# A change to a kernel

A Trainium2 kernel in raw Bass. Each change is traced through the code before it is run; then its result is given, and at the end why.

## The inputs

From the reference program:

~~~python
D_MODEL = 1024
BATCH = 1
SEQ = 512
DEPTH = 1
DEC_BATCH = 8
DEC_SEQ = 1
PAST_LEN = 4096
PAGE_SIZE = 128
RET_HEADS = 4
RET_DK = 128
RET_DV = 128
RET_WIDTH = RET_HEADS * RET_DV
SSD_HEADS = 8
SSD_HEAD_DIM = 64
SSD_WIDTH = SSD_HEADS * SSD_HEAD_DIM
SSD_GROUPS = 2
SSD_STATE = 128
CONV_WIDTH = 4
CONV_CH = SSD_WIDTH + 2 * SSD_GROUPS * SSD_STATE
MIX_WIDTH = RET_WIDTH + SSD_WIDTH
CHUNK = 128
MEM_TOKENS = 256
X_HEADS = 4
X_HEAD_DIM = D_MODEL // X_HEADS
D_FF = 2816
ROPE_BASE = 10000.0
EPS = 1e-6
Q_END = RET_HEADS * RET_DK
K_END = Q_END + RET_HEADS * RET_DK
V_END = K_END + RET_WIDTH
G_END = V_END + RET_WIDTH
Z_END = G_END + SSD_WIDTH
XBC_END = Z_END + CONV_CH
IN_PROJ_WIDTH = XBC_END + SSD_HEADS
kernel_name = 'hymba_retnet_ssd_macaron_memxattn_step'
~~~

## The kernel

This version passes the check below. Parts that the changes do not touch are left out, as marked.

~~~python
from contextlib import ExitStack
import numpy as np
import concourse.bass as bass
from concourse import mybir
F32 = mybir.dt.float32
F32R = mybir.dt.float32r
ALU = mybir.AluOpType
ACT = mybir.ActivationFunctionType
AX_X = mybir.AxisListType.X
P = 128
D = 1024
DT = D // P
SEQ = 512
NS = 8
T = NS + SEQ
# ... lines 16 to 24 left out
CH = 128
NCH = SEQ // CH
MEM = 256
MT = MEM // P
XH = 4
# ... lines 30 to 58 left out
NORM_LIST = [("ffn1", 8, T), ("mix", 8, T), ("mem", 8, MEM), ("ssd", 5, T), ("x", 8, T), ("ffn2", 8, T),
# ... lines 60 to 87 left out
def tables():
    half = 64
    inv = (10000.0 ** (-np.arange(half) / half)).astype(np.float32)
    pos = np.concatenate([np.full(NS, 4096.0), np.arange(SEQ)]).astype(np.float32)
    ang = (inv[:, None] * pos[None, :]).astype(np.float32)
# ... lines 93 to 114 left out
def build(nc, A):
    ctx = ExitStack()
    with ctx:
# ... lines 118 to 167 left out
        q_t, att_p, oa_lo = region("q", HT4, [("q_t", [P, HR, T])], [("att_p", [P, 2, XH * MEM])],
# ... lines 169 to 173 left out
        g_t, ret_lo, pick_q_hi, qr_hi, att_0 = region("g", HT4, [("g_t", [P, HR, T])],
# ... lines 175 to 177 left out
                                                             [("att_0", [P, XH, SEQ])])
        z_t, ssd_lo, att_1 = region("z", HT4, [("z_t", [P, 4, T])], [("ssd_lo", [P, 4, T])],
                                    [("att_1", [P, XH, SEQ])])
        ret_s, c_ret, mem_t, mem_k, ob_lo = region("h", HT4,
                                            [("ret_s", [P, 2, HR * P]), ("c_ret", [P, 2 * HR * CH + HR])],
                                            [("mem_t", [P, 8, MEM])], [("mem_k", [P, 8, MEM])],
                                            [("ob_lo", [P, 4, T])])
        (v_t, ret_w, ret_k, ret_qd, rope, conv_in,
# ... lines 186 to 188 left out
         cache, s_rows, s_stat, y_out) = region("scratch", 6528,
                         [("v_t", [P, NCH, HR * P]), ("ret_w", [P, HR * CH]), ("ret_k", [P, HR * P]),
# ... lines 191 to 198 left out
                         [("cache", [P, 3, 2048]), ("s_rows", [NS * XH, MEM]), ("s_stat", [NS * XH, 4])],
# ... lines 200 to 215 left out
        decay = sb("decay", [P, 2, NCH * HS], F32, mix)
        att_s = sb("att_s", [P, 2, 3 * XH], F32, mix)
# ... lines 218 to 228 left out
        def m_tile(t, k):
            return flat(t)[:, k * MEM:(k + 1) * MEM]
# ... lines 231 to 235 left out
        pick_h = flat(x_hi)[0:LOW + HR, DT * MEM:DT * MEM + HR * P].rearrange("p (h c) -> p h c", h=HR)
        inv_parts = flat(x_lo)[0:LOW + HR, DT * MEM:DT * MEM + T]
        inv_hi, inv_lo = inv_parts[0:HR, :], inv_parts[LOW:LOW + HR, :]
        pick_r = flat(x_hi)[0:LOW + NS * XH, 0:NS * XH * P].rearrange("p (r c) -> p r c", r=NS * XH)
        sr = flat(x_lo)[0:LOW + NS * XH, 0:MEM]
# ... lines 241 to 362 left out
        def row_tiles(w):
            if w == MEM:
                return [(t * P, P, t * P) for t in range(MT)]
            return [(NS + c * CH, CH, c * CH) for c in range(NCH)] + [(0, NS, SEQ)]
# ... lines 367 to 381 left out
        def norm_diag_dve(name):
            root, inv, n = row_parts(name)
            r = NORM_AT[name]
            nc.vector.wait_ge(row_std_done, r + 1)
            nc.vector.reciprocal(inv, root).then_inc(row_inv_done, 1)
            nc.vector.wait_ge(row_inv_done, r + 1)
            nc.vector.tensor_tensor(diag[:, 0:n, :], ident.unsqueeze(1).to_broadcast([P, n, P]),
                                    inv.unsqueeze(2).to_broadcast([P, n, P]),
# ... lines 390 to 559 left out
        def v4(ap, n=HR):
            return ap.rearrange("p (h c) -> p h c", h=n)
# ... lines 562 to 591 left out
        def token_cols(t):
            return chunk(t) if t < NCH else slice(0, P)
# ... lines 594 to 617 left out
        def v_act():
# ... lines 619 to 626 left out
            for t in range(NCH):
# ... lines 628 to 631 left out
            for r in (0, 2 * LOW):
                ins = nc.scalar.activation(vs[r:r + NS, :], bank(4, rows=NS), ACT.Copy,
                                           scale=row_std[0:NS, 1, NCH:NCH + 1])
# ... lines 635 to 639 left out
        def v_dve():
# ... lines 641 to 646 left out
            do(nc.vector.tensor_tensor(heads(dt_x), heads(bank(5, NDT)),
                                       row_parts("mix")[1].unsqueeze(2).to_broadcast([P, TOKT, HS]), ALU.mult))
            do(nc.vector.tensor_tensor(heads(dt_x), heads(dt_x),
                                       dt_bias.unsqueeze(1).to_broadcast([P, TOKT, HS]), ALU.add))
# ... lines 651 to 653 left out
            nc.vector.scalar_tensor_tensor(out=vs[LOW:LOW + NS, :], in0=bank(4, rows=NS),
                                           scalar=row_std[0:NS, 1, NCH:NCH + 1], in1=f32(vs[0:NS, :]), op0=ALU.mult,
# ... lines 656 to 669 left out
            nc.vector.scalar_tensor_tensor(out=heads(a_dt), in0=heads(dt_r), scalar=-1.0,
                                           in1=a_exp[:, :].unsqueeze(1).to_broadcast([P, TOKT, HS]),
# ... lines 672 to 698 left out
        def ret_a_dve(c):
# ... lines 700 to 703 left out
            nc.vector.tensor_tensor(v4(ret_k[:, :]), v4(bank(5)),
                                    c_ret[:, RET_TABLES:RET_TABLES + HR].unsqueeze(2).to_broadcast([P, HR, P]),
                                    ALU.mult)
            nc.vector.tensor_tensor(v4(ret_qd[:, :]), q_t[:, :, chunk(c)], v4(c_ret[:, HR * CH:2 * HR * CH]),
# ... lines 708 to 719 left out
        def ret_b_act(c):
            nc.scalar.wait_ge(ret_b, c + 1)
            nc.scalar.activation(q_t[:, :, chunk(c)], v4(bank(6)), ACT.Copy).then_inc(ret_y, 1)
# ... lines 723 to 771 left out
        def conv_s_dve():
            do = own_v.do
            taps = xf[:, 0, 0:TAPS * 8 * NS]
            total = xf[:, 1, 0:8 * NS]
            do(nc.vector.tensor_tensor(taps.rearrange("p (x b) -> p x b", b=NS),
                                       conv_s[:, :, :].rearrange("p t (n b) -> p (t n) b", b=NS),
                                       small[:, 0:TAPS * 8].unsqueeze(2).to_broadcast([P, TAPS * 8, NS]), ALU.mult))
            do(nc.vector.tensor_reduce(total, taps.rearrange("p (t x) -> p x t", t=TAPS), AX_X, ALU.add))
            nc.vector.tensor_tensor(total.rearrange("p (n b) -> p n b", b=NS),
                                    total.rearrange("p (n b) -> p n b", b=NS),
                                    conv_b.unsqueeze(2).to_broadcast([P, 8, NS]), ALU.add).then_inc(conv_s_sum, 1)
# ... lines 783 to 789 left out
        def cum_pe():
            nc.tensor.wait_ge(dt_done, 1)
            nc.tensor.wait_ge(ret_w_done, NCH)
            nc.tensor.matmul(bank(4, NCH * HS), upper, a_dt[:, 0:NCH * HS], start=True, stop=True)
            nc.tensor.matmul(bank(4, NCH * HS, NCH * HS), ones, a_dt[:, 0:NCH * HS],
                             start=True, stop=True).then_inc(cum_raw, 1)
        def cum_dve():
            n = NCH * HS
# ... lines 798 to 802 left out
        def cum_act():
            nc.scalar.wait_ge(cum_diff, 1)
            nc.scalar.activation(decay[:, :, :], decay[:, :, :], ACT.Exp).then_inc(decay_done, 1)
            nc.scalar.activation(dt_e[0:NS, 0:HS], a_dt[0:NS, NCH * HS:TOKT * HS], ACT.Exp).then_inc(a_s_exp, 1)
        def ssd_a_pe(c):
            if c == 0:
                nc.tensor.wait_ge(xc_done, 8)
                nc.tensor.wait_ge(cum_diff, 1)
                nc.tensor.wait_ge(ret_y, NCH)
                nc.tensor.wait_ge(ret_s_done, NCH)
# ... lines 813 to 845 left out
        def ssd_a_dve(c):
# ... lines 847 to 850 left out
            nc.vector.tensor_tensor(v4(xdt[:, :], HS), v4(bank(4), HS),
                                    dt_r[:, heads].unsqueeze(2).to_broadcast([P, HS, HP]),
# ... lines 853 to 861 left out
            for g in range(SG):
                w = v4(ssd_l[:, g * 4 * CH:(g + 1) * 4 * CH], 4)
                ins = nc.vector.tensor_tensor(w, bank(5, CH, (SG + g) * CH).unsqueeze(1).to_broadcast([P, 4, CH]), w,
# ... lines 865 to 886 left out
        def ssd_pool(c):
            heads = slice(c * HS, (c + 1) * HS)
            nc.gpsimd.wait_ge(ea_done, c + 1)
            for g in range(SG):
                e = v4(ssd_e[:, g * 4 * CH:(g + 1) * 4 * CH], 4)
                ins = nc.gpsimd.tensor_tensor(e, e, cb[:, SG + g, chunk(c)].unsqueeze(1).to_broadcast([P, 4, CH]),
# ... lines 893 to 897 left out
            nc.gpsimd.tensor_tensor(v4(xdd[:, :], HS), v4(xdt[:, :], HS),
                                    decay[:, 0, heads].unsqueeze(2).to_broadcast([P, HS, HP]),
                                    ALU.mult).then_inc(xdd_done, 1)
            if c:
                nc.gpsimd.wait_ge(ssd_s_done, c)
                nc.gpsimd.tensor_tensor(v4(ssd_sd[:, :], HS), v4(ssd_s[:, :], HS),
                                        decay[:, 1, heads].unsqueeze(2).to_broadcast([P, HS, HP]),
                                        ALU.mult).then_inc(ssd_sd_done, 1)
            if c + 1 < NCH:
                au_pool(c + 1)
        def au_pool(c):
            if c == 0:
                nc.gpsimd.wait_ge(dt_done, 1)
                nc.gpsimd.wait_ge(ret_b, NCH)
            else:
                nc.gpsimd.wait_ge(ssd_a, c)
            nc.gpsimd.tensor_tensor(v4(ssd_au[:, :], HS), upper.unsqueeze(1).to_broadcast([P, HS, CH]),
                                    a_dt[:, c * HS:(c + 1) * HS].unsqueeze(2).to_broadcast([P, HS, CH]),
# ... lines 916 to 990 left out
        def smp_rows_pe():
            nc.tensor.wait_ge(ssd_y, NCH)
            nc.tensor.wait_ge(ssd_s_done, NCH)
# ... lines 994 to 1000 left out
        def decb_pe():
            nc.tensor.wait_ge(dm_done, 1)
            nc.tensor.wait_ge(lmat_raw, NCH)
# ... lines 1004 to 1016 left out
        def smp_rows_dve():
            nc.vector.wait_ge(smp_rows, 1)
            nc.vector.tensor_tensor(v4(y_rows, HS), v4(bank(5, rows=NS), HS),
                                    dt_r[0:NS, NCH * HS:TOKT * HS].unsqueeze(2).to_broadcast([NS, HS, HP]),
# ... lines 1021 to 1068 left out
        def masks_dve():
# ... lines 1070 to 1072 left out
            column = own_column.rearrange("p (a b) -> p a b", a=NS).unsqueeze(1)
            for out, source, n in ((q_mask, q_t[:, :, 0:NS], HR), (c_mask, cb[:, SG:2 * SG, 0:NS], SG)):
                ins = nc.vector.tensor_tensor(out.rearrange("p (h a b) -> p h a b", h=n, a=NS),
                                              source.unsqueeze(3).to_broadcast([P, n, NS, NS]),
                                              column.to_broadcast([P, n, NS, NS]), ALU.mult)
# ... lines 1078 to 1092 left out
        def rs_r_act():
            nc.scalar.wait_ge(y_back, 1)
            nc.scalar.wait_ge(masks_done, 1)
            nc.scalar.activation(q_t[:, :, 0:NS], v4(bank(6, HR * NS)), ACT.Copy).then_inc(rs_r, 1)
# ... lines 1097 to 1103 left out
        def spread_ones(out, rows, n):
            return nc.gpsimd.tensor_tensor(out, fold[0:rows, 0:n].unsqueeze(2).to_broadcast([rows, n, P]),
                                           ones[0:rows, :].unsqueeze(1).to_broadcast([rows, n, P]), ALU.mult)
        def smp_pool():
            def block(p):
# ... lines 1109 to 1115 left out
                nc.gpsimd.tensor_tensor(blocks_hi[:, p % 2, :].rearrange("p (b c) -> p b c", b=n),
                                        f32(source).unsqueeze(1).to_broadcast([R3, n, w]),
                                        own.unsqueeze(2).to_broadcast([R3, n, w]), ALU.mult).then_inc(block_done, 1)
# ... lines 1119 to 1131 left out
            def decay(p):
# ... lines 1133 to 1137 left out
                nc.gpsimd.tensor_tensor(piece, piece,
                                        decb[:, :].rearrange("p (b h) -> p b h", b=NS)[:, 4 * q:4 * q + 4,
                                                                                       4 * g:4 * g + 4]
                                        .unsqueeze(3).to_broadcast([P, 4, 4, HP]), ALU.mult).then_inc(state_decayed, 1)
            nc.gpsimd.wait_ge(vs_done, 1)
            nc.gpsimd.wait_ge(ssd_b, NCH)
            nc.gpsimd.wait_ge(a_s_exp, 1)
            nc.gpsimd.tensor_tensor(dm[:, :].rearrange("p (b h) -> p b h", b=NS),
                                    dt_e[0:NS, 0:HS].unsqueeze(1).to_broadcast([NS, NS, HS]),
                                    eye_s.unsqueeze(2).to_broadcast([NS, NS, HS]), ALU.mult).then_inc(dm_done, 1)
# ... lines 1148 to 1152 left out
            nc.gpsimd.wait_ge(ssd_s_done, NCH)
# ... lines 1154 to 1185 left out
        def gn_s_act():
            nc.scalar.wait_ge(gn_centred, HR + 1)
            nc.scalar.activation(q_t[:, :, 0:NS], v4(bank(6, HR * NS)), ACT.Copy)
            nc.scalar.activation(gn_s[:, :, 0:NS], v4(bank(6, HR * NS)), ACT.Square).then_inc(gn_squared, 1)
# ... lines 1190 to 1249 left out
        def gated_dve(n):
            if n == 0:
                nc.vector.wait_ge(gates_done, 8)
                nc.vector.wait_ge(ssd_y, NCH)
# ... lines 1254 to 1258 left out
        def gated_square_act(n):
# ... lines 1260 to 1263 left out
            else:
                ins = nc.scalar.activation(v4(sq[:, 0, 0:4 * NS]), cx[:, :, 0:NS], ACT.Square)
# ... lines 1266 to 1346 left out
        def xkv_pe():
# ... lines 1348 to 1352 left out
            gemm(W_XK, mem_tiles, x_lo_done, SPLIT0["mem"], width=MEM, after=after)
# ... lines 1354 to 1386 left out
        def xkv_dve():
# ... lines 1388 to 1390 left out
            ssd_b_dve(NCH - 1)
            nc.vector.wait_ge(rstd_done, NORM_AT["mem"] + 1)
            steps = slots("dve")
            for j in range(16):
                st = W_XK if j < 8 else W_XV
                ahead(unit_lo, st, (j % 8) // RING, j % RING)
                if j < 8:
                    nc.vector.wait_ge(unit_done, W_XK.u0 + j + 1)
                    nc.vector.wait_ge(x_lo_done, SPLIT0["mem"] + 8)
                    nc.vector.tensor_tensor(mem_k[:, j, :], bank(2 * (j % 2), MEM), rstd[:, 0:MEM],
# ... lines 1401 to 1424 left out
        inv_done = sem("inv_done")
        pr_done = sem("pr_done")
# ... lines 1427 to 1448 left out
        NROW = NS * XH
# ... lines 1450 to 1457 left out
        def q_rows_act(i):
# ... lines 1459 to 1463 left out
            nc.scalar.activation(qr_hi[0:NS, :], bank(4, MEM, rows=NS), ACT.Copy).then_inc(qr_hi_done, 1)
        def q_rows_dve(i):
            nc.vector.wait_ge(qr_hi_done, i + 1)
            nc.vector.tensor_tensor(qr_hi[LOW:LOW + NS, :], bank(4, MEM, rows=NS), f32(qr_hi[0:NS, :]),
                                    ALU.subtract).then_inc(qr_lo_done, 1)
        def q_spread_pe(i):
# ... lines 1470 to 1472 left out
            for b in range(NS):
                if i and b == 4:
                    nc.tensor.wait_ge(cache_used, 2 * i)
                out = ps[:, 4 * BANK + b * MEM:4 * BANK + (b + 1) * MEM]
                mm = nc.tensor.matmul(out, pick_q_hi[:, b, :], qr_hi[:, :], start=True, stop=True)
                if b % 4 == 3:
                    mm.then_inc(qb_done, 1)
        def s_scores_dve(i):
            for n in (2 * i, 2 * i + 1):
                nc.vector.wait_ge(cache_loaded[n % 3], 16 * (n // 3 + 1))
                nc.vector.wait_ge(qb_done, n + 1)
                for q in range(4):
                    b = 4 * (n % 2) + q
                    for m in range(MT):
                        keys, at = cache[:, n % 3, (q * MT + m) * MEM:(q * MT + m + 1) * MEM], m * NROW + b * XH + i
                        query = ps[:, 4 * BANK + b * MEM:4 * BANK + (b + 1) * MEM]
                        ins = nc.vector.tensor_tensor_reduce(keys, keys, query, 1.0, 0.0,
                                                             ALU.mult, ALU.add, att_c[:, 0, at:at + 1])
                ins.then_inc(cache_used, 1)
        def xq_pe():
            def after(j):
                if j >= 2:
                    (q_spread_pe if j % 2 else q_rows_pe)(j // 2 - 1)
            gemm(W_XQ, x_tiles, x_lo_done, SPLIT0["x"], after=after, norm="x")
        def xq_act():
            for j in range(8):
                ahead(unit_hi, W_XQ, j // RING, j % RING)
                if j >= 2 and j % 2 == 0:
                    q_rows_act(j // 2 - 1)
        def xq_dve():
            for j in range(8):
                nc.vector.wait_ge(unit_done, W_XQ.u0 + j + 1)
                nc.vector.tensor_tensor(two(qx(j)), tile_halves(2 * (j % 2)), two(rstd[:, :]),
                                        ALU.mult).then_inc(pair_free[j % 2], 1)
                ahead(unit_lo, W_XQ, j // RING, j % RING)
                if j >= 2:
                    (s_scores_dve if j % 2 else q_rows_dve)(j // 2 - 1)
        def picks_pool():
            nc.gpsimd.wait_ge(unit_done, W_OUT.u0 + 8)
            nc.gpsimd.memset(f32(qr_hi[:, :]), 0.0).then_inc(picks_made, 1)
            spread_ones(pick_q_hi[:, :, :], LOW + NS, NS).then_inc(picks_made, 1)
        def pick_rows_pool():
            nc.gpsimd.wait_ge(unit_done, W_XQ.u0 + 8)
            spread_ones(pick_r, LOW + NROW, NROW).then_inc(picks_made, 1)
        def score_pe(c):
            b = 2 * (c % 2)
            if c < 2:
                nc.tensor.wait_ge(pair_free[c], W_XO.freed)
            else:
                nc.tensor.wait_ge(ex_done, c - 1)
            if c == 0:
                nc.tensor.wait_ge(pair_free[1], W_XO.freed)
            for i in range(XH):
                out = ps[:, b * BANK + i * MEM:b * BANK + (i + 1) * MEM]
                for d in range(2):
                    mm = nc.tensor.matmul(out, qx(2 * i + d)[:, chunk(c)], mem_k[:, 2 * i + d, :],
                                          start=d == 0, stop=d == 1)
            mm.then_inc(sc_done, 1)
        def att_stats(c):
            return (att_s[:, c % 2, i * XH:(i + 1) * XH] for i in range(3))
        def softmax_dve(c):
            mx, total, inv = att_stats(c)
            b = 2 * (c % 2)
            nc.vector.wait_ge(sc_done, c + 1)
            own_v.do(nc.vector.tensor_reduce(mx, ps[:, b * BANK:(b + 2) * BANK].rearrange("p (i m) -> p i m", i=XH),
                                             AX_X, ALU.max))
            nc.vector.tensor_scalar(mx, mx, -X_SCALE, None, ALU.mult).then_inc(mx_done, 1)
        def softmax_act(c):
            mx, total, inv = att_stats(c)
            b = 2 * (c % 2)
            nc.scalar.wait_ge(mx_done, c + 1)
            if c >= 2:
                nc.scalar.wait_ge(pt_done, c - 1)
            for i in range(XH):
                ins = nc.scalar.activation(att_p[:, c % 2, i * MEM:(i + 1) * MEM],
                                           ps[:, b * BANK + i * MEM:b * BANK + (i + 1) * MEM], ACT.Exp,
                                           bias=mx[:, i:i + 1], scale=X_SCALE, accum_out=total[:, i:i + 1])
            ins.then_inc(ex_done, 1)
        def probs_dve(c):
            mx, total, inv = att_stats(c)
            nc.vector.wait_ge(ex_done, c + 1)
            nc.vector.reciprocal(inv, total).then_inc(inv_done, 1)
        def probs_act(c):
            mx, total, inv = att_stats(c)
            nc.scalar.wait_ge(inv_done, c + 1)
            for i in range(XH):
# ... lines 1559 to 1564 stand in the diff
                nc.tensor.wait_ge(cache_used, NS - 1)
            else:
                nc.tensor.wait_ge(at_done, c)
            for i in range(XH):
                for m in range(MT):
                    mm = nc.tensor.transpose(bank(4 + m, P, i * P), att_p[:, c % 2, i * MEM + m * P:i * MEM + (m + 1) * P],
                                             ident)
            mm.then_inc(pt_done, 1)
        def turned_act(c):
            nc.scalar.wait_ge(pt_done, c + 1)
            if c == 0:
                nc.scalar.wait_ge(qb_done, NS)
            for m, att in enumerate((att_0, att_1)):
                ins = nc.scalar.activation(att[:, :, c * CH:(c + 1) * CH], v4(bank(4 + m)), ACT.Copy)
            ins.then_inc(at_done, 1)
        O_BANKS = (0, 1, 4, 5)
        def o_pe(n):
            i, b = n // 2, O_BANKS[n % 4]
            if n == 0:
                nc.tensor.wait_ge(at_done, NCH)
            if n >= 4:
                nc.tensor.wait_ge(o_lo, n - 3)
            for m, att in enumerate((att_0, att_1)):
                mm = nc.tensor.matmul(bank(b), mem_v[:, m, n * P:(n + 1) * P], att[:, i, :],
                                      start=m == 0, stop=m == 1)
            mm.then_inc(o_done, 1)
        def o_act(n):
            nc.scalar.wait_ge(o_done, n + 1)
            nc.scalar.activation(o_tiles(n)[0][:, NS:T], bank(O_BANKS[n % 4]), ACT.Copy).then_inc(o_hi, 1)
        def o_dve(n):
            nc.vector.wait_ge(o_hi, n + 1)
            hi, lo = o_tiles(n)
            nc.vector.tensor_tensor(lo[:, NS:T], bank(O_BANKS[n % 4]), f32(hi[:, NS:T]), ALU.subtract).then_inc(o_lo, 1)
        def cache_pool():
            picks_pool()
# ... lines 1600 to 1605 stand in the diff
                    pick_rows_pool()
                nc.gpsimd.dma_start(cache[:, n % 3, :], A["cache"][n]).then_inc(cache_loaded[n % 3], 16)
        def s_softmax_pe():
            nc.tensor.wait_ge(cache_used, NS)
            for m in range(MT):
                mm = nc.tensor.transpose(bank(6, P, m * P, rows=NROW), att_c[:, 0, m * NROW:(m + 1) * NROW], ident)
            mm.then_inc(srow_done, 1)
        def s_max_dve():
            nc.vector.wait_ge(srow_done, 1)
            own_v.do(nc.vector.tensor_reduce(s_stat[:, 0:1], bank(6, MEM, rows=NROW), AX_X, ALU.max))
            nc.vector.tensor_scalar(s_stat[:, 0:1], s_stat[:, 0:1], -X_SCALE, None, ALU.mult).then_inc(smx_done, 1)
        def s_exp_act():
            nc.scalar.wait_ge(smx_done, 1)
            nc.scalar.activation(s_rows[:, :], bank(6, MEM, rows=NROW), ACT.Exp, bias=s_stat[:, 0:1], scale=X_SCALE,
                                 accum_out=s_stat[:, 1:2]).then_inc(sex_done, 1)
        def s_probs_dve():
            nc.vector.wait_ge(sex_done, 1)
            own_v.do(nc.vector.reciprocal(s_stat[:, 2:3], s_stat[:, 1:2]))
            nc.vector.tensor_scalar(s_rows[:, :], s_rows[:, :], s_stat[:, 2:3], None, ALU.mult).then_inc(spr_done, 1)
        def s_probs_act():
            nc.scalar.wait_ge(spr_done, 1)
            nc.scalar.wait_ge(unit_done, W_XQ.u0 + 8)
            nc.scalar.activation(sr[0:NROW, :], s_rows[:, :], ACT.Copy).then_inc(sr_hi_done, 1)
        def s_lo_dve():
            nc.vector.wait_ge(sr_hi_done, 1)
            nc.vector.tensor_tensor(sr[LOW:LOW + NROW, :], s_rows[:, :], f32(sr[0:NROW, :]), ALU.subtract).then_inc(sr_lo_done, 1)
        def s_spread_pe(b):
            if b == 0:
                nc.tensor.wait_ge(sr_lo_done, 1)
                nc.tensor.wait_ge(picks_made, 3)
            elif b == 1:
                nc.tensor.wait_ge(ex_done, NCH)
            else:
                nc.tensor.wait_ge(cache_used, NS + b - 1)
            for i in range(XH):
                at = (6 - 4 * (b % 2)) * BANK + i * MEM
                mm = nc.tensor.matmul(ps[:, at:at + MEM], pick_r[:, b * XH + i, :], sr, start=True, stop=True)
            mm.then_inc(ab_done, 1)
        def s_values_dve(b):
            n = NS + b
            nc.vector.wait_ge(cache_loaded[n % 3], 16 * (n // 3 + 1))
            nc.vector.wait_ge(ab_done, b + 1)
            for t in range(DT):
                values, at = cache[:, n % 3, t * MEM:(t + 1) * MEM], (6 - 4 * (b % 2)) * BANK + (t // 2) * MEM
                ins = nc.vector.tensor_tensor_reduce(values, values, ps[:, at:at + MEM], 1.0, 0.0, ALU.mult, ALU.add,
                                                     att_c[:, 1, t * NS + b:t * NS + b + 1])
            ins.then_inc(cache_used, 1)
        def so_act():
            nc.scalar.wait_ge(cache_used, 2 * NS)
            for a, hi in enumerate((oa_hi, ob_hi)):
                ins = nc.scalar.activation(hi[:, :, 0:NS], v4(att_c[:, 1, a * 4 * NS:(a + 1) * 4 * NS]), ACT.Copy)
            ins.then_inc(so_hi, 1)
        def so_dve():
            nc.vector.wait_ge(so_hi, 1)
            for a, (hi, lo) in enumerate(((oa_hi, oa_lo), (ob_hi, ob_lo))):
                ins = nc.vector.tensor_tensor(lo[:, :, 0:NS], v4(att_c[:, 1, a * 4 * NS:(a + 1) * 4 * NS]),
                                              f32(hi[:, :, 0:NS]), ALU.subtract)
            ins.then_inc(so_lo, 1)
        def att_pe():
            score_pe(0)
            q_rows_pe(XH - 1)
            score_pe(1)
            q_spread_pe(XH - 1)
            score_pe(2)
            s_softmax_pe()
            turn_pe(0)
            score_pe(3)
            turn_pe(1)
            s_spread_pe(0)
            turn_pe(2)
            s_spread_pe(1)
            turn_pe(3)
            for n in range(8):
                if n < 6:
                    s_spread_pe(n + 2)
                o_pe(n)
            nc.tensor.wait_ge(so_lo, 1)
        def att_act():
            softmax_act(0)
            q_rows_act(XH - 1)
            probs_act(0)
# ... lines 1687 to 1700 stand in the diff
            so_act()
            o_act(7)
        def att_dve():
            softmax_dve(0)
            q_rows_dve(XH - 1)
            probs_dve(0)
            softmax_dve(1)
            s_scores_dve(XH - 1)
            softmax_dve(2)
            s_max_dve()
            probs_dve(1)
            s_probs_dve()
            s_lo_dve()
            softmax_dve(3)
            probs_dve(2)
            s_values_dve(0)
            probs_dve(3)
            s_values_dve(1)
            for b in range(2, NS):
                s_values_dve(b)
                o_dve(b - 2)
            o_dve(NS - 2)
            so_dve()
            o_dve(NS - 1)
        def final_dve():
            norm_diag_dve("final")
            nc.vector.wait_ge(rstd_done, NORM_AT["final"] + 1)
            nc.vector.wait_ge(unit_done, UNITS)
            for k in range(DT):
                nc.vector.scalar_tensor_tensor(out=y_out[:, k, :], in0=h[:, k, :], scalar=gain("final", k),
                                               in1=rstd[:, :], op0=ALU.mult, op1=ALU.mult).then_inc(xf_done, 1)
        block = ctx.enter_context(nc.Block())
        def load_unit(v, j, src, cols, first=False):
            if not first:
                nc.sync.wait_ge(w_lo, v - RAW + 1)
            nc.sync.dma_start(w_raw[j % RAW][:, 0:cols], src).then_inc(w_loaded[j % RAW], 16)
        @block.sync
        def _(sp):
            sp.dma_start(gains[:, :], A["gains"]).then_inc(gains_loaded, 16)
            for name, st in STAGES.items():
                src = A["w_" + name]
                head = RAW if st.u0 == 0 else 0
                for n in range(head):
                    load_unit(n, n, src[n], st.cols, first=True)
                    if n == 0:
                        for q in range(4):
                            sp.dma_start(h[:, 2 * q:2 * q + 2, :], A["xT"][:, 2 * q:2 * q + 2, :]).then_inc(h_loaded[q], 16)
                    else:
                        sp.dma_start(square[:, :], A["c_square"]).then_inc(square_loaded, 16)
                with sp.Fori(head // 2, st.units // 2) as i:
                    for j in range(2):
                        load_unit(i * 2 + (st.u0 + j), (st.u0 + j) % 2,
                                  src[bass.ds(i * 2 + j, 1)].rearrange("o p c -> (o p) c"), st.cols)
            r = NORM_AT["final"]
            for k in range(0, DT, 2):
                sp.wait_ge(xf_done, MADE0["final"] + k + 2)
                sp.dma_start(A["o_y"][:, k:k + 2, :], y_out[:, k:k + 2, :]).then_inc(y_stored, 16)
            sp.wait_ge(y_stored, 16 * (DT // 2))
        @block.scalar
        def _(act):
            act.sem_inc(pair_free[0], 1)
            act.sem_inc(pair_free[1], 1)
            split_first(0)
            act.wait_ge(gains_loaded, 16)
            for n in range(DT):
                if n % 2 == 0:
                    act.wait_ge(h_loaded[n // 2], 16)
                gained_hi("ffn1", n, h[:, n, :], x_hi[:, n, :])
                norm_square("ffn1", n, h[:, n, :])
                if n in (3, 7):
                    split_first(1 + n // 4)
            act.wait_ge(square_loaded, 16)
            ffn_act("up1", "down1", "ffn1", "mix", 0)
            norm_of_h_act("mix")
            qk_act()
            v_act()
            xbc_act()
            gz_act()
            xkv_act()
            residual_act(W_OUT, "x")
# ... lines 1781 to 1828 left out
        def _(pool):
# ... lines 1830 to 1838 left out
            pool.wait_ge(ret_s_done, NCH)
            pool.dma_start(A["o_ret_p"], ret_s[:, (NCH - 1) % 2, :]).then_inc(ret_stored, 16)
# ... lines 1841 to 1843 left out
            for c in range(NCH):
# ... lines 1845 to 1865 left out
def lay_out(i):
# ... lines 1867 to 1895 left out
    keys = i["cache_mem_k"][0].reshape(2, 4, MT, P, XH, D // XH).transpose(4, 0, 3, 1, 2, 5).reshape(2 * XH, P, -1)
    values = i["cache_mem_v"][0].reshape(NS, MEM, DT, P).transpose(0, 3, 2, 1).reshape(NS, P, DT * MEM)
    a["cache"] = cat([keys, values], 0)
    return a
OUTS = {"o_y": (P, DT, T), "o_ret_p": (P, HR * P), "o_ssm_p": (P, HS * HP), "o_conv_p": (P, 8, TAPS - 1),
        "o_conv_s": (P, TAPS - 1, 8 * NS), "o_ret_s": (HR, P, NS * P), "o_ssm_s": (SG, P, NS * 4 * HP),
        "o_mem_k": (P, DT, MEM), "o_mem_v": (P, MT, D)}
def give(r):
    y = r["o_y"].transpose(2, 1, 0).reshape(T, D)
    return (y[NS:].reshape(1, SEQ, D), y[:NS].reshape(NS, 1, D),
# ... lines 1906 to 1908 left out
            r["o_mem_k"].transpose(2, 1, 0).reshape(1, 1, MEM, XH, D // XH),
            r["o_mem_v"].transpose(1, 0, 2).reshape(1, 1, MEM, XH, D // XH),
# ... lines 1911 to 1925 left out
~~~

## The check

Each version is built for the chip and then run in the instruction-level simulator with its race detector on. The run must end, and the outputs must be finite and agree with the reference within bounds. A version can fail by a data race, a semaphore race, a deadlock, NaN or inf, wrong values, a read of memory that it has not written, or a refusal by the build. The simulator fills memory that was never written with NaN and refuses most reads of bytes that still belong to an earlier tile.

## Change 1, to the kernel above

~~~diff
--- before.py
+++ after.py
@@ -1559,6 +1559,11 @@
                 p = att_p[:, c % 2, i * MEM:(i + 1) * MEM]
                 ins = nc.scalar.activation(p, p, ACT.Copy, scale=inv[:, i:i + 1])
             ins.then_inc(pr_done, 1)
+        def probs_pool(c):
+            mx, total, inv = att_stats(c)
+            nc.gpsimd.wait_ge(inv_done, c + 1)
+            p = v4(att_p[:, c % 2, :])
+            nc.gpsimd.tensor_tensor(p, p, inv.unsqueeze(2).to_broadcast([P, XH, MEM]), ALU.mult).then_inc(pr_done, 1)
         def turn_pe(c):
             nc.tensor.wait_ge(pr_done, c + 1)
             if c == 0:
@@ -1600,6 +1605,9 @@
             for i in range(3):
                 nc.gpsimd.wait_ge(state_stored[i], 16 * len(range(i, PIECES, 3)))
             for n in range(2 * NS):
+                if n == NS + 3:
+                    for c in range(1, NCH):
+                        probs_pool(c)
                 if n >= 3:
                     nc.gpsimd.wait_ge(cache_used, n - 2)
                 if n == NS:
@@ -1687,14 +1695,11 @@
             softmax_act(1)
             s_exp_act()
             turned_act(0)
-            probs_act(1)
             s_probs_act()
             softmax_act(2)
             turned_act(1)
-            probs_act(2)
             softmax_act(3)
             turned_act(2)
-            probs_act(3)
             turned_act(3)
             for n in range(7):
                 o_act(n)
~~~

### Trace

1. Hunks, in the diff's order.
- Hunk 1 defines `probs_pool(c)`: waits `inv_done`, multiplies `att_p[:, c % 2, :]` in place by `inv` on GpSimd, increments `pr_done`.
- Hunk 2 calls it in `cache_pool` at `n == NS + 3` (11), for c = 1, 2, 3, ahead of the `cache_used` wait and DMA 11.
- Hunk 3 removes `probs_act(1)`, `(2)`, `(3)` from `att_act`; `probs_act(0)` stays.

2. Operands. `v4(att_p[:, c % 2, :])` splits 1024 columns into [P, 4, 256]. `att_stats` gives `inv` as `att_s[:, c % 2, 8:12]`, [P, 4]; `unsqueeze(2).to_broadcast([P, XH, MEM])` gives [P, 4, 256]. Head i gets `inv[:, i]`, as in the removed loop. Both tensors are SBUF, so the ban on PSUM for GpSimd is not touched. The region's element type is not printed. A Pool `tensor_tensor` with a broadcast operand, in place, already stands in `ssd_pool` (`e, e, cb...`); the new operands have the same form, with matching shapes.

3. Increment counts. `pr_done` gets 1 from ACT for c=0, then 2, 3, 4 from Pool. `turn_pe(c)` waits for c+1, and the total stays 4. Could Pool's first increment arrive before ACT's and release `turn_pe(0)` early? `probs_pool(1)` waits `inv_done >= 2`; `probs_dve(1)` waits `ex_done >= 2`; that increment sits on the last activation of `softmax_act(1)`, behind `probs_act(0)` in ACT's queue. The Trainium skill page on TensorE calls the ACT queue strict FIFO, and increments fire at completion. ACT's increment therefore precedes Pool's.

4. Is Pool able to reach the hook? DMAs 0 to 10 come first; n=10 waits `cache_used >= 8`, supplied by `s_scores_dve(3)`. At n=8, `pick_rows_pool` waits for the XQ units only, so `picks_made` reaches 3 ahead of the hook. DVE reaches `s_scores_dve(3)` after `softmax_dve(1)`, which needs scores 1 and no Pool probability. The hook is reached.

5. Cycle check, c=1. Pool needs `inv_done` 2. DVE passes `softmax_dve(2)` (score 2 needs `ex_done` 1) and `s_max_dve` (PE's `s_softmax_pe`, `cache_used` 8), then `probs_dve(1)`. Nothing there waits for `pr_done` 2. PE does `turn_pe(0)` on ACT's increment, score 3 on `ex_done` 2, then `turn_pe(1)` on Pool's 2 and `at_done` 1. ACT supplies the latter in `turned_act(0)`.

6. c=2. `probs_dve(2)` follows `softmax_dve(3)` (`sc_done` 4) and waits `ex_done` 3. `softmax_act(2)` needs `pt_done` 1 and, in ACT order, `s_probs_act`, whose `spr_done` comes from DVE ahead of `softmax_dve(3)`. Pool then makes `pr_done` 3. PE runs `s_spread_pe(0)` with `sr_lo_done` and `picks_made` 3, then `turn_pe(2)`.

7. c=3. DVE does `s_values_dve(0)` on cache piece 8, loaded before the hook, and `ab_done` 1. `probs_dve(3)` waits `ex_done` 4: `softmax_act(3)` needs `pt_done` 2 and `mx_done` 4, both above. Pool makes `pr_done` 4, PE passes `s_spread_pe(1)` and `turn_pe(3)`. Pieces 9 and 10 are also already loaded; piece 11 is first needed by `s_values_dve(3)`. Pool then waits `cache_used >= 9`, given by `s_values_dve(0)`, which waits for nothing in DMA 11. The order has no cycle.

8. Reuse of `att_p`. Does `softmax_act(3)` write slot 1 while Pool works on c=1? It waits `pt_done >= 2`, behind `turn_pe(1)` and `pr_done` 2. Pool reads slot 1 only after `ex_done` 2 through `inv_done` 2. Slot 0 for c=2 sits behind `ex_done` 3, hence `pt_done` 1. The aliased `oa_lo` is written by `o_dve(0)`, behind `at_done` 4, thus `pr_done` 4.

9. Reuse of `att_s`. The removed ACT waits also ordered `total`: `softmax_act(3)` overwrites `total` slot 1, which `probs_dve(1)` reads. Its `pt_done` 2 now runs through Pool's `inv_done` 2, later than that read. `probs_dve(3)` rewrites `inv` slot 1 behind `ex_done` 4, hence after `pr_done` 2. `mx` columns are separate, and `softmax_dve(3)` waits `sc_done` 4, reached through `ex_done` 2.

10. Pool neighbours. The GPSIMD page of the Trainium skill warns that consecutive Pool instructions do not order different cores. The three multiplies keep every partition on its own core, none reads another's output, and the cache DMAs touch `cache` in another region, so the warning finds nothing.

11. Weighing. Values are the same product, with no new PSUM access. The riskiest access is Pool's in-place write of slot 1 against `softmax_act(3)`, closed by `nc.scalar.wait_ge(pt_done, c - 1)`. The remaining doubts are the two-engine `pr_done`, ordered in step 3, and the unprinted dtype. The forecast is a pass.

Verdict before the run: it passes the check (chance of passing: 85 in 100).

### Result

The version passed the check.

## Why change 1 passed

A near version deadlocked:

~~~text
DeadlockException: Deadlock detected!
simulate(): machine quiescent with 19 timeline(s) still parked — deadlock:
  core 0 I-1146: parked on SemWait { wait: SyncWait { sync_type: semaphore, id: 220, ant_name: Some("pt_done"), wait_mode: sem_ge_imm, wait_value: Some(2), wait_reg: None }, receive_overhead_ns: 8 }
  core 0 I-2563: parked on SemWait { wait: SyncWait { sync_type: semaphore, id: 240, ant_name: Some("ab_done"), wait_mode: sem_ge_imm, wait_value: Some(1), wait_reg: None }, receive_overhead_ns: 7 }
[cut]
~~~

From that version to this one:

~~~diff
--- before.py
+++ after.py
@@ -1606,11 +1606,11 @@
                 nc.gpsimd.wait_ge(state_stored[i], 16 * len(range(i, PIECES, 3)))
             for n in range(2 * NS):
+                if n == NS + 3:
+                    for c in range(1, NCH):
+                        probs_pool(c)
                 if n >= 3:
                     nc.gpsimd.wait_ge(cache_used, n - 2)
                 if n == NS:
                     pick_rows_pool()
-                if n == NS + 3:
-                    for c in range(1, NCH):
-                        probs_pool(c)
                 nc.gpsimd.dma_start(cache[:, n % 3, :], A["cache"][n]).then_inc(cache_loaded[n % 3], 16)
         def s_softmax_pe():
~~~

The weakest point is where the three Pool multiplies sit in the Pool queue. In this version `probs_pool(1)` to `probs_pool(3)` stand before `nc.gpsimd.wait_ge(cache_used, n - 2)` at n = 11. That wait asks for 9. The scores supply only 8, and the ninth increment is from `s_values_dve(0)`, which waits `ab_done` 1. `s_spread_pe(0)` makes that increment, and PE issues it after `turn_pe(1)`, which waits `pr_done` 2, now Pool's own increment.

In the near version the multiplies follow the wait, which closes a ring: Pool on `cache_used` 9, DVE on `ab_done` 1, PE in `turn_pe(1)` on `pr_done` 2, Pool again. The message shows the `ab_done` 1 waiter, and a `pt_done` 2 waiter, likely `turned_act(1)`, held up because `turn_pe(1)` never ran. The Pool and PE waits are not in the printed part and are read from the code.

In the passing order Pool needs only `cache_used` 8 (at n = 10) before the multiplies. The rule is from the code: a wait early in an engine's stream must not depend on an increment that comes later in that same stream.

On a chip. No chip run of this version is shown, and a pass in the simulator leaves that open.

The trace in hindsight. The forecast was right. Steps 4 to 7 decided it: step 4 has `cache_used` 8 at n = 10 supplied by `s_scores_dve(3)` (by the code, four calls of `s_scores_dve` with two increments each make the 8), and step 7 puts the wait for 9 after the multiplies. It says `s_values_dve(0)` waits for nothing in DMA 11, and steps 5 to 7 give the PE order, but the trace never says that the multiplies behind that wait would deadlock. Step 2 left the element type of `att_p` open; the pass settles that the build and the value check accept it. Step 8 rested in part on `o_tiles`, which is left out, for which call writes `oa_lo`.

To carry over. When work moves onto another engine's queue, trace each wait standing ahead of it there: the increment that meets the wait must not itself need the moved work, through any chain of engines.
